# A change to a kernel

A Trainium2 kernel in Tile for eight cores. Each change is traced through the code before it is run; then its result is given, and at the end why.

## The inputs

From the reference program:

~~~python
D_MODEL = 1024
BATCH = 1
SEQ = 256
DEPTH = 2
D_FF = 2816
FFN_RESIDUAL = 0.5
SSD_HEADS = 16
SSD_HEAD_DIM = 64
D_SSM = SSD_HEADS * SSD_HEAD_DIM
SSD_GROUPS = 2
D_STATE = 128
CONV_WIDTH = 4
CHUNK = 128
CONV_CH = D_SSM + 2 * SSD_GROUPS * D_STATE
POOL_WINDOWS = (2, 4, 8, 16)
POOL_GROUP = 256
D_POOL = POOL_GROUP * len(POOL_WINDOWS)
IN_PROJ = D_SSM + CONV_CH + SSD_HEADS + D_POOL
D_MIX_EVEN = D_SSM + D_POOL
ATTN_HEADS = 16
ATTN_KV_HEADS = 4
ATTN_GROUP = ATTN_HEADS // ATTN_KV_HEADS
ATTN_HEAD_DIM = 64
WINDOW = 128
BLOCK = 128
QKV_DIM = (ATTN_HEADS + 2 * ATTN_KV_HEADS) * ATTN_HEAD_DIM
MEM_LEN = 256
MEM_HEADS = 4
MEM_HEAD_DIM = D_MODEL // MEM_HEADS
EPS = 1e-6
N_EVEN = (DEPTH + 1) // 2
N_ODD = DEPTH // 2
kernel_name = "hybrid_ssd_pool_swa_macaron_trunk"
~~~

The reference program's inputs, by name, type and shape, before any split over the cores:

~~~text
x: bfloat16 [1, 256, 1024]
mem: bfloat16 [1, 256, 1024]
mem_norm: bfloat16 [1024]
mem_wkv: bfloat16 [1024, 2048]
mem_knorm: bfloat16 [256]
ffn1_norm: bfloat16 [2, 1024]
ffn1_wi: bfloat16 [2, 1024, 5632]
ffn1_wo: bfloat16 [2, 2816, 1024]
mix_norm: bfloat16 [2, 1024]
ssd_in_proj: bfloat16 [1, 1024, 3600]
ssd_conv_w: bfloat16 [1, 4, 1536]
ssd_conv_b: bfloat16 [1, 1536]
ssd_dt_bias: bfloat16 [1, 16]
ssd_a_log: bfloat16 [1, 16]
ssd_d: bfloat16 [1, 16]
ssd_norm: bfloat16 [1, 1024]
pool_w: bfloat16 [1, 4, 256, 256]
pool_scale: bfloat16 [1, 1024]
even_out_proj: bfloat16 [1, 2048, 1024]
attn_wqkv: bfloat16 [1, 1024, 1536]
attn_bqkv: bfloat16 [1, 1536]
attn_qnorm: bfloat16 [1, 64]
attn_knorm: bfloat16 [1, 64]
attn_sinks: bfloat16 [1, 16]
attn_wo: bfloat16 [1, 1024, 1024]
attn_bo: bfloat16 [1, 1024]
xattn_norm: bfloat16 [2, 1024]
xattn_wq: bfloat16 [2, 1024, 1024]
xattn_qnorm: bfloat16 [2, 256]
xattn_wo: bfloat16 [2, 1024, 1024]
ffn2_norm: bfloat16 [2, 1024]
ffn2_wi: bfloat16 [2, 1024, 5632]
ffn2_wo: bfloat16 [2, 2816, 1024]
~~~

## The kernel

This version passes the check below. Parts that the changes do not touch are left out, as marked.

~~~python
import ml_dtypes
import numpy as np
import concourse.bass as bass
from concourse import mybir
BF = mybir.dt.bfloat16
HF = mybir.dt.float16
F32 = mybir.dt.float32
AF = mybir.ActivationFunctionType
OP = mybir.AluOpType
X_AX = mybir.AxisListType.X
GROUPS = [list(range(8))]
EPS = 1e-6
LOW = -41.0
ALL = ("core_a", "core_b", "hbm")
QUAD = ("core_a", "core_b")
def input_shard_spec():
    return {
        "ffn1_wo": (None, ALL, None),
        "ffn2_wo": (None, ALL, None),
        "ssd_dt_bias": (None, ALL),
        "ssd_a_log": (None, ALL),
        "ssd_d": (None, ALL),
        "ssd_norm": (None, ALL),
        "pool_w": (None, QUAD, "hbm", None),
        "pool_scale": (None, QUAD),
        "attn_sinks": (None, ALL),
        "attn_wo": (None, ALL, None),
        "xattn_wq": (None, None, QUAD),
        "xattn_wo": (None, ALL, None),
    }
def _tables():
    t = np.arange(128)
    ident = np.eye(128, dtype=np.float32)
# ... lines 34 to 57 left out
def kernel(tc, ins, outs):
    nc = tc.nc
    out = outs[0]
    sy, ve, ac, pe, gp = nc.sync, nc.vector, nc.scalar, nc.tensor, nc.gpsimd
# ... lines 62 to 70 left out
    with contextlib.ExitStack() as st:
        cp = st.enter_context(tc.sbuf_pool(name="const", bufs=1))
        wp = st.enter_context(tc.sbuf_pool(name="wts", bufs=1))
        ffp = st.enter_context(tc.sbuf_pool(name="ffw", bufs=3))
        xp = st.enter_context(tc.sbuf_pool(name="xch", bufs=1))
        kp = st.enter_context(tc.sbuf_pool(name="work", bufs=2))
        psA = st.enter_context(tc.psum_pool(name="psA", bufs=4))
        psO = st.enter_context(tc.psum_pool(name="psO", bufs=2))
        psR = st.enter_context(tc.psum_pool(name="psR", bufs=2))
        ac.preload_act_table_set("natural_log_exp_and_others")
        cbf = cp.tile([128, 160], BF, name="cbf")
        xin = [kp.tile([128, 1024], BF, name="xin") for _ in range(2)]
        cf = cp.tile([128, 272], F32, name="cf")
        G = cp.tile([80, 128], BF, name="G")
        ac.dma_start(out=xin[0][:], in_=ins["x"][0][0:128, :])
        ac.dma_start(out=cbf[:], in_=c_bf[:, :])
        for i, n in enumerate(("ffn1_norm", "mix_norm", "xattn_norm", "ffn2_norm")):
            ac.dma_start(out=G[16 * i : 16 * i + 16, :], in_=ins[n][:, :].rearrange("l (k p) -> (l k) p", p=128))
        ac.dma_start(out=G[64:72, :], in_=ins["mem_norm"][:].rearrange("(k p) -> k p", p=128))
        ac.dma_start(out=G[72:80, :], in_=ins["attn_bo"][0].rearrange("(k p) -> k p", p=128))
        ac.dma_start(out=xin[1][:], in_=ins["x"][0][128:256, :])
        ac.dma_start(out=cf[:], in_=c_f32[:, :])
        pid = sy.partition_id()
        wi_t, wo_t = {}, {}
        def load_wi(key, name, l, split=1, after=None):
            wi = ffp.tile([128, 2, 8, 352], BF, name="wi")
            gate(wi[0:1, 0, 0, 0:1], after)
            n = 8 // split
            for s in range(split):
                for g in range(2):
                    sy.dma_start(
                        out=wi[:, g, s * n : s * n + n, :],
                        in_=ins[name + "_wi"][l].rearrange("(k p) c -> p k c", p=128)[
                            :, s * n : s * n + n, bass.ds(pid * 352 + g * 2816, 352)
                        ],
                    )
            wi_t[key] = wi
        def load_wo(key, name, l, after=None):
            wo = ffp.tile([128, 3, 1024], BF, name="wo")
            gate(wo[0:1, 0, 0:1], after)
            src = ins[name + "_wo"][l]
            sy.dma_start(out=wo[:, 0:2, :], in_=src[0:256, :].rearrange("(k p) c -> p k c", p=128))
            sy.dma_start(out=wo[0:96, 2, :], in_=src[256:352, :])
            wo_t[key] = wo
        def gate(dst, after):
            if after is not None:
                ve.tensor_copy(dst, after)
        load_wi(0, "ffn1", 0, split=2)
        xo = kp.tile([32, 1024], BF, name="xo", tag="junk", bufs=1)
        for h in range(2):
            sy.dma_start(out=xo[16 * h : 16 * h + 16, :], in_=ins["x"][0][bass.ds(pid * 16 + 128 * h, 16), :])
        load_wo(0, "ffn1", 0)
        gid = pid // 4
        hid = pid // 2
        win = ffp.tile([128, 8, 642], BF, name="win", tag="wi")
        wsrc = ins["ssd_in_proj"][0].rearrange("(k p) c -> p k c", p=128)
        for dst, o, n in (
            (0, gid * 128 + 2048, 128),
            (128, gid * 128 + 2304, 128),
            (256, pid * 128 + 1024, 128),
            (640, pid * 2 + 2560, 2),
            (384, pid * 128, 128),
            (512, pid * 128 + 2576, 128),
        ):
            sy.dma_start(out=win[:, :, dst : dst + n], in_=wsrc[:, :, bass.ds(o, n)])
        rows = []
        V = cp.tile([32, 128], BF, name="V")
        def vrows(n, src):
            i = len(rows)
            rows.extend([0] * n)
            sy.dma_start(out=V[i : i + n, :], in_=src)
            return i
        cw, cb = ins["ssd_conv_w"][0], ins["ssd_conv_b"]
        offs = [gid * 128 + 1024, gid * 128 + 1280, pid * 128]
        i_cw = [vrows(4, cw[:, bass.ds(o, 128)]) for o in offs]
        i_cb = [vrows(1, cb[:, bass.ds(o, 128)]) for o in offs]
        i_sn = vrows(1, ins["ssd_norm"][:, :])
        i_ps = vrows(2, ins["pool_scale"][:, :].rearrange("o (k p) -> (o k) p", p=128))
        i_kn = vrows(2, ins["mem_knorm"][:].rearrange("(k p) -> k p", p=128))
        i_qn = vrows(4, ins["xattn_qnorm"][:, :].rearrange("l (k p) -> (l k) p", p=128))
        i_aq = len(rows)
        rows.extend([0, 0])
        for j, n in enumerate(("attn_qnorm", "attn_knorm")):
            for d in range(2):
                sy.dma_start(out=V[i_aq + j : i_aq + j + 1, 64 * d : 64 * d + 64], in_=ins[n][:, :])
        nv = len(rows)
        R = cp.tile([1, 264], BF, name="R")
        for i, n in enumerate(("ssd_dt_bias", "ssd_a_log", "attn_sinks", "ssd_d")):
            sy.dma_start(out=R[:, 2 * i : 2 * i + 2], in_=ins[n][:, :])
        bq = ins["attn_bqkv"]
        sy.dma_start(out=R[:, 8:136], in_=bq[:, bass.ds(pid * 128, 128)])
        sy.dma_start(out=R[:, 136:200], in_=bq[:, bass.ds(hid * 64 + 1024, 64)])
        sy.dma_start(out=R[:, 200:264], in_=bq[:, bass.ds(hid * 64 + 1280, 64)])
        pm = cp.tile([128, 3, 128], F32, name="pm")
        sy.dma_start(out=pm[:], in_=c_pool[bass.ds(pid, 1), :, :, :].rearrange("o p a b -> (o p) a b"))
        gm = cp.tile([128, 8], F32, name="gm")
        sy.dma_start(out=gm[:], in_=c_gmask[bass.ds(pid, 1), :, :].rearrange("o p a -> (o p) a"))
        pw = wp.tile([128, 256], BF, name="pw")
        sy.dma_start(out=pw[:], in_=ins["pool_w"][0][0])
        chf = cp.tile([128, 128], HF, name="chf")
        sy.dma_start(out=chf[:], in_=c_hf[:, :])
        identh = chf[:]
        identb, sumb, sumhb = cbf[:, 0:128], cbf[:, 128:144], cbf[:, 144:160]
        identf, trif, sumf = cf[:, 0:128], cf[:, 128:256], cf[:, 256:272]
        memt, W = [], {}
        def load_mem(after):
            wmix = ffp.tile([128, 3, 1024], BF, name="wmix", tag="wo")
            wkv = wp.tile([128, 8, 384], BF, name="wkv", tag="wq", bufs=2)
            for h in range(2):
                memt.append(kp.tile([128, 1024], BF, name="memt", tag="xin"))
# ... lines 181 to 192 left out
        def load_x(l, after):
            wq = wp.tile([128, 8, 256], BF, name=f"wq{l}", tag="wq", bufs=2)
            gate(wq[0:1, 0, 0:1], after)
            sy.dma_start(out=wq[:], in_=ins["xattn_wq"][l].rearrange("(k p) c -> p k c", p=128))
            wxo = wp.tile([128, 1024], BF, name=f"wxo{l}", tag="wxo", bufs=2)
            sy.dma_start(out=wxo[:], in_=ins["xattn_wo"][l])
            wq_t.append(wq)
            wxo_t.append(wxo)
        def load_swa(after):
            wqkv = wp.tile([128, 8, 256], BF, name="wqkv", tag="wq", bufs=2)
            asrc = ins["attn_wqkv"][0].rearrange("(k p) c -> p k c", p=128)
            gate(wqkv[0:1, 0, 0:1], after)
            for dst, o, n in ((0, pid * 128, 128), (128, hid * 64 + 1024, 64), (192, hid * 64 + 1280, 64)):
                sy.dma_start(out=wqkv[:, :, dst : dst + n], in_=asrc[:, :, bass.ds(o, n)])
            ab = cp.tile([128, 2, 256], F32, name="ab")
            sy.dma_start(out=ab[:], in_=c_alibi[bass.ds(pid, 1), :, :, :].rearrange("o p a b -> (o p) a b"))
            wao = wp.tile([128, 1024], BF, name="wao", tag="wxo", bufs=2)
            sy.dma_start(out=wao[:], in_=ins["attn_wo"][0])
            W.update(wqkv=wqkv, wao=wao, ab=ab)
        ones_b = cp.tile([128, 128], BF, name="ones_b")
        ve.memset(ones_b[:], 1.0)
        ones_f = cp.tile([128, 128], F32, name="ones_f")
        gp.memset(ones_f[:], 1.0)
        epst = cp.tile([128, 1], F32, name="epst")
        ve.memset(epst[:], EPS)
        def rsqrt(dst, src, scale, tmp_shape):
            t = kp.tile(tmp_shape, F32, name="rsq%d" % tmp_shape[1])
            ac.activation(t[:], src, AF.Ln, bias=epst[0 : tmp_shape[0], :], scale=scale)
            ac.activation(dst, t[:], AF.Exp, scale=-0.5)
        ps = psR.tile([128, 80], BF, name="pr")
        pe.transpose(ps[:], G[:], identb[0:80, 0:80])
        gT = cp.tile([128, 80], F32, name="gT")
        ve.tensor_copy(gT[:], ps[:])
        def gain(i):
            return gT[:, 8 * i : 8 * i + 8]
        g_ffn1 = [gain(0), gain(1)]
        g_mix = [gain(2), gain(3)]
        g_xat = [gain(4), gain(5)]
        g_ffn2 = [gain(6), gain(7)]
        g_mem, bo_T = gain(8), gain(9)
        Xr = []
        ps = psR.tile([128, 8, 32], BF, name="pr")
        for k in range(8):
            pe.transpose(ps[:, k, :], xo[:, 128 * k : 128 * k + 128], identb[0:32, 0:32])
        for h in range(2):
            X = cp.tile([128, 8, 16], F32, name=f"X{h}")
            ve.tensor_copy(X[:], ps[:, :, 16 * h : 16 * h + 16])
            Xr.append(X)
        def norm_T(src, g, dst):
            for c in range(2):
                pt = psA.tile([128, 4, 128], BF, name="pa")
                for k in range(4):
                    pe.transpose(pt[:, k, :], src[:, 512 * c + 128 * k : 512 * c + 128 * k + 128], identb)
                xg = kp.tile([128, 4, 128], F32, name="xg0")
                ve.tensor_tensor(
                    xg[:], pt[:], g[:, 4 * c : 4 * c + 4].unsqueeze(2).to_broadcast([128, 4, 128]), op=OP.mult
                )
                hi = dst[:, :, 0, 4 * c : 4 * c + 4].rearrange("p t k -> p k t")
                ac.copy(hi, xg[:])
                ve.tensor_tensor(dst[:, :, 1, 4 * c : 4 * c + 4].rearrange("p t k -> p k t"), xg[:], hi, op=OP.subtract)
            junk = kp.tile([128, 1024], BF, name="junk", bufs=1)
            ss = kp.tile([128, 1], F32, name="ss")
            ac.activation(junk[:], src, AF.Square, accum_out=ss[:])
            rs = kp.tile([128, 1], F32, name="rs")
            rsqrt(rs[:], ss[:], 1.0 / 1024, [128, 1])
            return rs
        hT0, rsrow = [], []
        for h in range(2):
            t = kp.tile([128, 128, 2, 8], BF, name="mT")
            rs = norm_T(xin[h][:], g_ffn1[0], t[:])
            rb_ = kp.tile([128, 128], F32, name="rsb")
            ve.tensor_copy(rb_[:], rs[:].to_broadcast([128, 128]))
            pr = psR.tile([128, 128], F32, name="pr")
            pe.matmul(pr[:], rb_[:], identf, start=True, stop=True)
            rw = cp.tile([128, 128], F32, name=f"rsrow{h}")
            ve.tensor_copy(rw[:], pr[:])
            rsrow.append(rw)
            hT0.append(t)
        a32 = [xp.tile([128, 1024], F32, name=f"ra32_{h}") for h in range(2)]
        ah = [xp.tile([128, 1024], HF, name=f"rah_{h}") for h in range(2)]
        ab_ = [[xp.tile([128, 1024], BF, name=f"rab{b}_{h}") for h in range(2)] for b in range(2)]
        a2a = [a32, a32, ah, ab_[0], ab_[1], ab_[0], ab_[1], ab_[0]]
        g2 = [xp.tile([128, 128, 2, 8], BF, name=f"rg2_{h}") for h in range(2)]
        g1 = [[xp.tile([128, 128, 1, 8], HF, name=f"rg{b}_{h}") for h in range(2)] for b in range(2)]
        agt = [g2, g2, g1[0], g1[1], g1[0], g1[1], g1[0]]
        sst = [xp.tile([128, 8, 1], F32, name=f"rs_{h}") for h in range(2)]
        fin = ab_[1]
        shared = [t[:] for r in (a32, ah, ab_[0], ab_[1], g2, g1[0], g1[1]) for t in r]
        shared += [t[:] for t in sst]
        cc = st.enter_context(
            tc.collective(replica_groups=GROUPS, shared_outs=shared, sems=34)
        )
        sem_i = [0]
        def xchg(dst, src, **pat):
            s = cc.sems[sem_i[0]]
            sem_i[0] += 1
            inc = cc.remote_dma_broadcast_einops(dst, src, remote_sem=s, **pat)
            cc.wait_inc(s, inc, acquire=[dst], expected_ns=1700)
        def evac_send(b, h, po, scalar=None):
            dst = a2a[b][h]
            snd = kp.tile([128, 1024], dst.dtype, name="snd%d" % mybir.dt.size(dst.dtype), bufs=4 // mybir.dt.size(dst.dtype))
            if scalar is None:
                ac.copy(snd[:, 0:512], po[0][:])
                ve.tensor_copy(snd[:, 512:1024], po[1][:])
            else:
                ac.activation(snd[:, 0:512], po[0][:], AF.Copy, scale=scalar)
                ve.tensor_scalar(snd[:, 512:1024], po[1][:], scalar, None, op0=OP.mult)
            xchg(dst[:], snd[:], rearrange="R (S t) f -> S (R t) f")
        def reduce_send(b, h, c, g, extra=None):
            X, ra, hT = Xr[h], a2a[b][h], agt[b][h]
            fine = b < 2
            pr = psR.tile([128, 8, 16], F32, name="pr")
            for k in range(8):
                pe.matmul(pr[:, k, :], ra[:, 128 * k : 128 * k + 128], sumf if fine else sumb, start=True, stop=True)
            ve.scalar_tensor_tensor(X[:], pr[:], c, X[:], op0=OP.mult, op1=OP.add)
            p2 = psR.tile([128, 16], F32, name="pr")
            if fine:
                sq = kp.tile([128, 8, 16], F32, name="sqf")
                ac.activation(sq[:], X[:], AF.Square)
                s1 = kp.tile([128, 16], F32, name="sqs")
                ve.tensor_reduce(s1[:], sq[:].rearrange("p k t -> p t k"), axis=X_AX, op=OP.add)
                pe.matmul(p2[:], ones_f[:], s1[:], start=True, stop=True)
            else:
                sq = kp.tile([128, 8, 16], BF, name="sq")
                ac.activation(sq[:], X[:], AF.Square)
                for k in range(8):
                    pe.matmul(p2[:], ones_b[:], sq[:, k, :], start=k == 0, stop=k == 7)
            xg = kp.tile([128, 8, 16], F32, name="xg")
            ve.tensor_tensor(xg[:], X[:], g.unsqueeze(2).to_broadcast([128, 8, 16]), op=OP.mult)
            rr = kp.tile([128, 16], F32, name="rr")
            rsqrt(rr[:], p2[:], 1.0 / 1024, [128, 16])
            rrb = rr[:].unsqueeze(1).to_broadcast([128, 8, 16])
            if fine:
                hs = kp.tile([128, 16, 2, 8], BF, name="hs2")
                ve.tensor_tensor(xg[:], xg[:], rrb, op=OP.mult)
                hi = hs[:, :, 0, :].rearrange("p t k -> p k t")
                ac.copy(hi, xg[:])
                ve.tensor_tensor(hs[:, :, 1, :].rearrange("p t k -> p k t"), xg[:], hi, op=OP.subtract)
                xchg(
                    hT[:].rearrange("p (r t) s k -> p r t (s k)", r=8),
                    hs[:].rearrange("p t s k -> p t (s k)"),
                    repeat="R p t k -> S p R t k",
                )
            else:
                hs = kp.tile([128, 16, 8], HF, name="hs")
                ve.tensor_tensor(hs[:].rearrange("p t k -> p k t"), xg[:], rrb, op=OP.mult)
                xchg(hT[:].rearrange("p (r t) s k -> p r t (s k)", r=8), hs[:], repeat="R p t k -> S p R t k")
            if extra is not None:
                ve.tensor_tensor(X[:], X[:], extra.unsqueeze(2).to_broadcast([128, 8, 16]), op=OP.add)
            return hT
        def proj(o, hT, w, hstat):
            ks = [(q, k) for q in range(hT.shape[2]) for k in range(8)]
            for i, (q, k) in enumerate(ks):
                a, b_ = (hT[:, :, q, k], w(k)) if hstat else (w(k), hT[:, :, q, k])
                pe.matmul(o, a, b_, start=i == 0, stop=i == len(ks) - 1)
        def sigmoid_(a):
            ac.activation(a, a, AF.Exp, scale=-1.0)
            ac.activation(a, a, AF.Ln, bias=1.0)
            ac.activation(a, a, AF.Exp, scale=-1.0)
        def out_proj(lhs, rhs, nk, tag="po", pool=None):
            banks = [(pool or psO).tile([128, 512], F32, name=tag) for _ in range(2)]
            for k in range(nk):
                for i in range(2):
                    pe.matmul(
                        banks[i][:], lhs(k), rhs(k)[:, 512 * i : 512 * i + 512], start=k == 0, stop=k == nk - 1
                    )
            return banks
        def ffn(key, hT, b, h, rw=None):
            wi, wo = wi_t[key], wo_t[key]
            fine = rw is not None
            hd = kp.tile([128, 3, 128], BF, name="hd")
            lo = kp.tile([128, 3, 128], BF, name="hdl") if fine else None
            for j in range(3):
                pp = psA.tile([128, 2, 128], F32, name="pa")
                m = (128, 128, 96)[j]
                for g in range(2):
                    proj(pp[0:m, g, :], hT, lambda k: wi[:, g, k, 128 * j : 128 * j + m], False)
                gct = kp.tile([128, 128], F32, name="gc", bufs=3)
                gut = kp.tile([128, 128], F32, name="gu", bufs=3)
                g, u, gc, gu, hj = pp[0:m, 0, :], pp[0:m, 1, :], gct[0:m, :], gut[0:m, :], hd[0:m, j, :]
                if fine:
                    ve.tensor_tensor(gc, g, rw[0:m, :], op=OP.mult)
                    ve.tensor_scalar(gc, gc, LOW, None, op0=OP.max)
                    ve.tensor_tensor(gu, u, rw[0:m, :], op=OP.mult)
                    ve.tensor_tensor(gu, gu, gc, op=OP.mult)
                    sigmoid_(gc)
                    ve.tensor_tensor(gu, gu, gc, op=OP.mult)
                    ac.copy(hj, gu)
                    ve.tensor_tensor(lo[0:m, j, :], gu, hj, op=OP.subtract)
                else:
                    ve.tensor_scalar(gc, g, LOW, None, op0=OP.max)
                    ve.tensor_tensor(gu, u, gc, op=OP.mult)
                    sigmoid_(gc)
                    ve.tensor_tensor(hj, gu, gc, op=OP.mult)
            kk = (128, 128, 96)
            terms = [(t, k) for k in range(3) for t in ((hd, lo) if fine else (hd,))]
            po = out_proj(
                lambda i: terms[i][0][0 : kk[terms[i][1]], terms[i][1], :],
                lambda i: wo[0 : kk[terms[i][1]], terms[i][1], :],
                len(terms),
            )
            evac_send(b, h, po)
        mix = {}
        def mix_consts():
            pv = psR.tile([128, 32], BF, name="pr")
            pe.transpose(pv[:, 0:nv], V[0:nv, :], identb[0:nv, 0:nv])
            vT = cp.tile([128, 32], F32, name="vT")
            ve.tensor_copy(vT[:, 0:nv], pv[:, 0:nv])
            pb = psA.tile([128, 264], F32, name="pa")
            pe.matmul(pb[:], ones_b[0:1, :], R[:], start=True, stop=True)
            rb = cp.tile([128, 264], F32, name="rb")
            ve.tensor_copy(rb[:], pb[:])
            av = cp.tile([128, 2], F32, name="av")
            ac.activation(av[:], rb[:, 2:4], AF.Exp)
            ve.tensor_scalar(av[:], av[:], -1.0, None, op0=OP.mult)
            dv = cp.tile([128, 1], F32, name="dv")
            ve.tensor_copy(dv[0:64, :], rb[0:64, 6:7])
            ve.tensor_copy(dv[64:128, :], rb[64:128, 7:8])
            dg = cp.tile([128, 12, 128], BF, name="dg")
            for j in range(3):
                for t in range(4):
                    ve.tensor_scalar(
                        dg[:, 4 * j + t, :], identb, vT[:, i_cw[j] + t : i_cw[j] + t + 1], None, op0=OP.mult
                    )
            qg = cp.tile([128, 4], F32, name="qg")
            ve.tensor_scalar(qg[:], vT[:, i_qn : i_qn + 4], 1.0 / 16, None, op0=OP.mult)
            aqg = cp.tile([128, 1], F32, name="aqg")
            ve.tensor_scalar(aqg[:], vT[:, i_aq : i_aq + 1], 1.0 / 8, None, op0=OP.mult)
            U = cp.tile([128, 2, 3, 259], BF, name="U")
            gp.memset(U[:, :, :, 0:3], 0.0)
            pwf = cp.tile([128, 256], F32, name="pwf")
            ve.tensor_copy(pwf[:], pw[:])
            mix.update(vT=vT, rb=rb, av=av, dv=dv, dg=dg, qg=qg, aqg=aqg, U=U, us=[], pwf=pwf)
        def ssd(hT, b, h):
            vT, rb, U, dg = mix["vT"], mix["rb"], mix["U"], mix["dg"]
            c0 = slice(3 + 128 * h, 131 + 128 * h)
            for js in ((0, 1), (2,)):
                pA = psA.tile([128, len(js), 128], F32, name="pa")
                for i, j in enumerate(js):
                    proj(pA[:, i, :], hT, lambda k: win[:, k, 128 * j : 128 * j + 128], False)
                sl = slice(js[0], js[-1] + 1)
                ac.copy(U[:, 0, sl, c0], pA[:])
                ve.tensor_tensor(U[:, 1, sl, c0], pA[:], U[:, 0, sl, c0], op=OP.subtract)
            pB = psA.tile([128, 512], F32, name="pa")
# ... lines 437 to 439 left out
            dv_ = kp.tile([128, 2], F32, name="dt_v")
            ve.tensor_tensor(dv_[:], pB[:, 256:258], rb[:, 0:2], op=OP.add)
            zx = kp.tile([128, 2, 128], F32, name="zx")
            ve.tensor_scalar(zx[:, 0, :], pB[:, 0:128], LOW, None, op0=OP.max)
            us = cp.tile([128, 128], F32, name=f"us{h}")
            ve.tensor_copy(us[:], pB[:, 128:256])
            mix["us"].append(us)
            dn = kp.tile([128, 2], F32, name="dt_n")
# ... lines 448 to 450 left out
            dt = kp.tile([128, 2], F32, name="dt")
            ve.scalar_tensor_tensor(dt[:], dv_[:], 0.0, dn[:], op0=OP.max, op1=OP.add)
            adt = kp.tile([128, 2], F32, name="adt")
            ve.tensor_tensor(adt[:], dt[:], mix["av"][:], op=OP.mult)
            adb = kp.tile([128, 2, 128], F32, name="adb")
            ve.tensor_copy(adb[:], adt[:].unsqueeze(2).to_broadcast([128, 2, 128]))
            xbc = kp.tile([128, 3, 128], F32, name="xbc")
            sgx = kp.tile([128, 2, 128], F32, name="sgx")
            for js in ((0, 1), (2,)):
                pC = psA.tile([128, len(js), 128], F32, name="pa")
# ... lines 461 to 476 left out
                sv = kp.tile([128, 2, 128], F32, name="sgv")
# ... lines 478 to 482 left out
                else:
                    ve.tensor_tensor(xbc[:, 2, :], v[:, 1, :], sv[:, 1, :], op=OP.mult)
                    sz = kp.tile([128, 128], F32, name="sz")
                    ve.tensor_tensor(sz[:], v[:, 0, :], sv[:, 0, :], op=OP.mult)
            BT, CT, xsT = xbc[:, 0, :], xbc[:, 1, :], xbc[:, 2, :]
            pD = psA.tile([128, 260], F32, name="pa")
# ... lines 489 to 492 left out
            acs = kp.tile([128, 4], F32, name="acs")
            ve.tensor_copy(acs[:], pD[:, 256:260])
            sg = kp.tile([128, 2, 128], F32, name="sgm")
# ... lines 496 to 500 left out
            if h == 1:
                ea = kp.tile([128, 2, 128], F32, name="ea")
                ac.activation(ea[:], pD[:, 0:256].rearrange("p (a b) -> p a b", a=2), AF.Exp)
            pP = psA.tile([128, 128], F32, name="pa")
# ... lines 505 to 507 left out
            pl = kp.tile([128, 128], F32, name="pl")
            ac.copy(pl[:], pP[:])
            pY = psA.tile([128, 2, 128], F32, name="pa")
            for i in range(2):
                pe.matmul(pY[:, i, :], mix["pwf"][:, 128 * i : 128 * i + 128], pl[:], start=True, stop=True)
            yp = kp.tile([128, 2, 2, 128], BF, name="yp")
# ... lines 514 to 517 left out
            pE = psA.tile([128, 128], F32, name="pa")
            pe.matmul(pE[:], BT, CT, start=True, stop=True)
            cbm = kp.tile([128, 128], F32, name="cbm")
            ve.tensor_tensor(cbm[:], pE[:], trif, op=OP.mult)
            M = kp.tile([128, 2, 128], F32, name="M")
            ve.tensor_tensor(M[:], sg[:], cbm[:].unsqueeze(1).to_broadcast([128, 2, 128]), op=OP.mult)
            pX = psA.tile([128, 128], F32, name="pa")
            pe.transpose(pX[:], xsT, identf)
            xr = kp.tile([128, 128], F32, name="xr")
# ... lines 527 to 530 left out
            pF = psA.tile([128, 128], F32, name="pa")
            if h == 1:
                Cs = kp.tile([128, 2, 128], F32, name="Cs")
# ... lines 534 to 539 left out
            if h == 0:
                de = kp.tile([128, 2], F32, name="de")
                ve.tensor_tensor(de[:], acs[:, 2:4], acs[:, 0:2], op=OP.subtract)
                ac.activation(de[:], de[:], AF.Exp)
                xd = kp.tile([128, 128], F32, name="xd")
# ... lines 545 to 548 left out
                pBt = psA.tile([128, 128], F32, name="pa")
                pe.transpose(pBt[:], BT, identf)
                bt = kp.tile([128, 128], F32, name="bt")
                ac.copy(bt[:], pBt[:])
                pS = psA.tile([128, 128], F32, name="pa")
                pe.matmul(pS[:], bt[:], xd[:], start=True, stop=True)
                stt = cp.tile([128, 128], F32, name="stt")
                ac.copy(stt[:], pS[:])
                mix["st"] = stt
            yg = kp.tile([128, 128], F32, name="yg")
            ve.scalar_tensor_tensor(yg[:], xsT, mix["dv"][:], pF[:], op0=OP.mult, op1=OP.add)
            ve.tensor_tensor(yg[:], yg[:], sz[:], op=OP.mult)
            sq = kp.tile([128, 128], F32, name="ysq")
            ac.activation(sq[:], yg[:], AF.Square)
            pQ = psR.tile([128, 1], F32, name="pr")
            pe.matmul(pQ[:], sq[:], ones_f[:, 0:1], start=True, stop=True)
            s1 = kp.tile([128, 1], F32, name="s1")
            ve.tensor_copy(s1[:], pQ[:])
            xchg(sst[h][:], s1[:], repeat="R p o -> S p R o")
            yn = kp.tile([128, 2, 128], BF, name="yn")
# ... lines 569 to 572 left out
            o2 = kp.tile([128, 1024], F32, name="o2", tag="o2", bufs=1)
# ... lines 574 to 576 left out
            gs = kp.tile([128, 8], F32, name="gs")
            gr = kp.tile([128, 1], F32, name="gr")
            ve.tensor_tensor(gs[:], sst[h][:, :, 0], gm[:], op=OP.mult)
            ve.tensor_reduce(gr[:], gs[:], axis=X_AX, op=OP.add)
            rg = kp.tile([128, 1], F32, name="rg")
            rsqrt(rg[:], gr[:], 1.0, [128, 1])
            snd = kp.tile([128, 1024], F32, name="snd4", bufs=1)
# ... lines 584 to 593 left out
        def mem_pre():
            mkT = cp.tile([128, 2, 256], F32, name="mkT")
            mv = cp.tile([128, 2, 128], HF, name="mv")
            for m in range(2):
                mT = kp.tile([128, 128, 2, 8], BF, name="mT")
                rm = norm_T(memt[m][:], g_mem, mT[:])
                pk = psA.tile([128, 384], F32, name="pa")
                proj(pk[:], mT, lambda k: W["wkv"][:, k, :], True)
                kn = kp.tile([128, 256], F32, name="kn", bufs=1)
                ve.tensor_scalar(kn[:], pk[:, 0:256], rm[:], None, op0=OP.mult)
                ac.activation(mv[:, m, :], pk[:, 256:384], AF.Copy, scale=rm[:])
                jk = kp.tile([128, 256], F32, name="jk", bufs=1)
                ss = kp.tile([128, 1], F32, name="mss")
                ac.activation(jk[:], kn[:], AF.Square, accum_out=ss[:])
                rs = kp.tile([128, 1], F32, name="mrs")
                rsqrt(rs[:], ss[:], 1.0 / 256, [128, 1])
                ve.tensor_scalar(kn[:], kn[:], rs[:], None, op0=OP.mult)
                pt = psA.tile([128, 2, 128], F32, name="pa")
# ... lines 612 to 621 left out
            mkh = cp.tile([128, 2, 256], HF, name="mkh")
            ac.copy(mkh[:], mkT[:])
            mix.update(mkT=mkT, mkh=mkh, mv=mv)
        def xattn(l, hT, b, h):
            wq, wxo, mv = wq_t[l], wxo_t[l], mix["mv"]
            mkT, D, idt = (mix["mkT"], F32, identf) if l == 0 else (mix["mkh"], HF, identh)
            pq = psA.tile([128, 256], F32, name="pa")
            proj(pq[:], hT, lambda k: wq[:, k, :], True)
            qb = kp.tile([128, 256], D, name="qb%d" % l, tag="ea")
            ve.tensor_copy(qb[:], pq[:])
            jk = kp.tile([128, 256], F32, name="jk", bufs=1)
            ss = kp.tile([128, 1], F32, name="xss")
            ac.activation(jk[:], qb[:], AF.Square, accum_out=ss[:])
            rs = kp.tile([128, 1], F32, name="xrs")
            rsqrt(rs[:], ss[:], 1.0 / 256, [128, 1])
            pt = psA.tile([128, 2, 128], D, name="pa")
            for d in range(2):
                pe.transpose(pt[:, d, :], qb[:, 128 * d : 128 * d + 128], idt)
            qT = kp.tile([128, 2, 128], D, name="qT%d" % l, tag="adb")
# ... lines 641 to 644 left out
            pS = psA.tile([128, 256], F32, name="pa")
            for d in range(2):
                pe.matmul(pS[:], qT[:, d, :], mkT[:, d, :], start=d == 0, stop=d == 1)
            mx = kp.tile([128, 1], F32, name="mx")
            ve.tensor_reduce(mx[:], pS[:], axis=X_AX, op=OP.max)
            nm = kp.tile([128, 1], F32, name="nm")
            ve.tensor_scalar(nm[:], mx[:], rs[:], -1.0, op0=OP.mult, op1=OP.mult)
            p = kp.tile([128, 256], HF, name="p")
            den = kp.tile([128, 1], F32, name="den")
            ac.activation(p[:], pS[:], AF.Exp, scale=rs[:], bias=nm[:], accum_out=den[:])
            rd = kp.tile([128, 1], F32, name="rd")
            ve.reciprocal(rd[:], den[:])
            pt = psA.tile([128, 2, 128], HF, name="pa")
            for m in range(2):
                pe.transpose(pt[:, m, :], p[:, 128 * m : 128 * m + 128], identh)
            pT = kp.tile([128, 2, 128], HF, name="pT")
            ve.tensor_copy(pT[:], pt[:])
            pO = psA.tile([128, 128], F32, name="pa")
            for m in range(2):
                pe.matmul(pO[:], mv[:, m, :], pT[:, m, :], start=m == 0, stop=m == 1)
            oT = kp.tile([128, 128], HF, name="oT")
            ac.copy(oT[:], pO[:])
            po = out_proj(lambda k: oT[:], lambda k: wxo[:], 1)
            evac_send(b, h, po, scalar=rd[:])
        att = {}
        def swa(hT, b, h):
            vT, rb, ab = mix["vT"], mix["rb"], W["ab"]
            if h == 0:
                att["kT"] = cp.tile([128, 256], HF, name="kT")
                att["v"] = cp.tile([128, 2, 64], HF, name="vatt")
            kT, vv = att["kT"], att["v"]
            pq = psA.tile([128, 256], F32, name="pa")
            proj(pq[:], hT, lambda k: W["wqkv"][:, k, :], True)
            qkv = kp.tile([128, 4, 64], F32, name="qkv", tag="sgm")
            ve.tensor_tensor(qkv[:].rearrange("p a b -> p (a b)"), pq[:], rb[:, 8:264], op=OP.add)
            sq = kp.tile([128, 3, 64], F32, name="asq")
            ac.activation(sq[:], qkv[:, 0:3, :], AF.Square)
            ss = kp.tile([128, 3], F32, name="ass")
            ve.tensor_reduce(ss[:], sq[:], axis=X_AX, op=OP.add)
            rs = kp.tile([128, 3], F32, name="ars")
            rsqrt(rs[:], ss[:], 1.0 / 64, [128, 3])
            qk = kp.tile([128, 4, 64], HF, name="qk")
            ve.tensor_tensor(qk[:, 0:3, :], qkv[:, 0:3, :], rs[:].unsqueeze(2).to_broadcast([128, 3, 64]), op=OP.mult)
            ve.tensor_copy(qk[:, 3, :], qk[:, 2, :])
            ac.copy(vv[:, h, :], qkv[:, 3, :])
            pt = psA.tile([128, 2, 128], HF, name="pa")
            for d in range(2):
                pe.transpose(pt[:, d, :], qk[:, 2 * d : 2 * d + 2, :].rearrange("p a b -> p (a b)"), identh)
            qT = kp.tile([128, 128], HF, name="aqT")
            ve.tensor_scalar(qT[:], pt[:, 0, :], mix["aqg"][:], None, op0=OP.mult)
            ve.tensor_scalar(
                kT[:, 128 * h : 128 * h + 128], pt[:, 1, :], vT[:, i_aq + 1 : i_aq + 2], None, op0=OP.mult
# ... lines 697 to 699 left out
            sb = kp.tile([128, 2, 256], F32, name="sb", tag="xin")
            for i in range(2):
                r = slice(64 * i, 64 * i + 64)
                pS = psA.tile([128, 256], F32, name="pa")
                pe.matmul(pS[:, 0:n], qT[r, :], kT[r, 0:n], start=True, stop=True)
                ve.tensor_tensor(sb[:, i, 0:n], pS[:, 0:n], ab[:, i, 256 - n : 256], op=OP.add)
            mx = kp.tile([128, 2], F32, name="amx")
            ve.tensor_reduce(mx[:], sb[:, :, 0:n], axis=X_AX, op=OP.max)
            ve.tensor_tensor(mx[:], mx[:], rb[:, 4:6], op=OP.max)
            nm = kp.tile([128, 2], F32, name="anm")
            ve.tensor_scalar(nm[:], mx[:], -1.0, None, op0=OP.mult)
            es = kp.tile([128, 2], F32, name="es")
            ve.tensor_tensor(es[:], rb[:, 4:6], mx[:], op=OP.subtract)
            den = kp.tile([128, 2], F32, name="aden")
            p = kp.tile([128, 2, 256], HF, name="ap", tag="M")
# ... lines 715 to 720 left out
            rd = kp.tile([128, 2], F32, name="ard")
# ... lines 722 to 724 left out
            pt = psA.tile([128, 2, 2, 128], HF, name="pa")
# ... lines 726 to 728 left out
            pT = kp.tile([128, 2, 2, 128], HF, name="apT", tag="Cs")
            ve.tensor_copy(pT[:, :, 0:nb, :], pt[:, :, 0:nb, :])
            pO = psA.tile([128, 128], F32, name="pa")
# ... lines 732 to 736 left out
            oT = kp.tile([128, 128], HF, name="oT")
            ac.copy(oT[:], pO[:])
            po = out_proj(lambda k: oT[:], lambda k: W["wao"][:], 1)
            evac_send(b, h, po)
        def ev(t):
            return t[0:1, 0, 0, 0:1]
        nx = [None, None]
        for h in range(2):
            ffn(0, hT0[h], 0, h, rsrow[h])
            if h == 0:
                mix_consts()
            nx[h] = reduce_send(0, h, 0.5, g_mix[0])
            if h == 0:
                load_mem(ev(nx[0]))
# ... lines 751 to 768 left out
        for h in range(2):
            ffn(1, cur[h], 3, h)
            nx[h] = reduce_send(3, h, 0.5, g_ffn1[1])
        cur = list(nx)
        load_x(1, ev(cur[0]))
        for h in range(2):
            ffn(2, cur[h], 4, h)
            nx[h] = reduce_send(4, h, 0.5, g_mix[1], extra=bo_T)
        cur = list(nx)
        load_wi(3, "ffn2", 1, after=ev(cur[0]))
        load_wo(3, "ffn2", 1)
        for h in range(2):
            swa(cur[h], 5, h)
            nx[h] = reduce_send(5, h, 1.0, g_xat[1])
        cur = list(nx)
        for h in range(2):
            xattn(1, cur[h], 6, h)
            nx[h] = reduce_send(6, h, 1.0, g_ffn2[1])
        cur = list(nx)
        for h in range(2):
            ffn(3, cur[h], 7, h)
            pf = [psO.tile([16, 512], F32, name="po") for _ in range(2)]
            fo = kp.tile([16, 1024], BF, name="fo", tag="snd2")
# ... lines 792 to 802 left out
~~~

## The check

Each version is built for the chip and then run in the instruction-level simulator with its race detector on. The run must end, and the outputs must be finite and agree with the reference within bounds. A version can fail by a data race, a semaphore race, a deadlock, NaN or inf, wrong values, a read of memory that it has not written, or a refusal by the build. The simulator fills memory that was never written with NaN and refuses most reads of bytes that still belong to an earlier tile. Tile gives a tile its slot at its first write; tiles of one tag take their slots in the order in which the code first writes them, while other ready work may be reordered; a deadlock over slots is found when the kernel is built.

## Change 1, to the kernel above

~~~diff
--- before.py
+++ after.py
@@ -11,6 +11,7 @@
 GROUPS = [list(range(8))]
 EPS = 1e-6
 LOW = -41.0
+LATER = 150
 ALL = ("core_a", "core_b", "hbm")
 QUAD = ("core_a", "core_b")
 def input_shard_spec():
@@ -76,20 +77,27 @@
         kp = st.enter_context(tc.sbuf_pool(name="work", bufs=2))
         psA = st.enter_context(tc.psum_pool(name="psA", bufs=4))
         psO = st.enter_context(tc.psum_pool(name="psO", bufs=2))
-        psR = st.enter_context(tc.psum_pool(name="psR", bufs=2))
+        psR = st.enter_context(tc.psum_pool(name="psR", bufs=1))
+        psD = st.enter_context(tc.psum_pool(name="psD", bufs=1))
+        def keep_warm(lhs, src, n, later):
+            with tc.high_priority(offset=-later):
+                d = psD.tile([128, 512], F32, name="pd")
+                for _ in range(n):
+                    pe.matmul(d[:, 0 : src.shape[-1]], lhs, src, start=True, stop=True)
         ac.preload_act_table_set("natural_log_exp_and_others")
         cbf = cp.tile([128, 160], BF, name="cbf")
         xin = [kp.tile([128, 1024], BF, name="xin") for _ in range(2)]
         cf = cp.tile([128, 272], F32, name="cf")
-        G = cp.tile([80, 128], BF, name="G")
+        G = cp.tile([64, 128], BF, name="G")
+        warm_t = kp.tile([128, 512], BF, name="warm_t", tag="snd2")
+        ve.memset(warm_t[:], 1.0)
         ac.dma_start(out=xin[0][:], in_=ins["x"][0][0:128, :])
+        G0 = cp.tile([16, 128], BF, name="G0")
+        ac.dma_start(out=G0[:], in_=ins["ffn1_norm"][:, :].rearrange("l (k p) -> (l k) p", p=128))
         ac.dma_start(out=cbf[:], in_=c_bf[:, :])
-        for i, n in enumerate(("ffn1_norm", "mix_norm", "xattn_norm", "ffn2_norm")):
-            ac.dma_start(out=G[16 * i : 16 * i + 16, :], in_=ins[n][:, :].rearrange("l (k p) -> (l k) p", p=128))
-        ac.dma_start(out=G[64:72, :], in_=ins["mem_norm"][:].rearrange("(k p) -> k p", p=128))
-        ac.dma_start(out=G[72:80, :], in_=ins["attn_bo"][0].rearrange("(k p) -> k p", p=128))
         ac.dma_start(out=xin[1][:], in_=ins["x"][0][128:256, :])
         ac.dma_start(out=cf[:], in_=c_f32[:, :])
+        keep_warm(warm_t[:, 0:128], warm_t[:], 12, 0)
         pid = sy.partition_id()
         wi_t, wo_t = {}, {}
         def load_wi(key, name, l, split=1, after=None):
@@ -116,23 +124,12 @@
             if after is not None:
                 ve.tensor_copy(dst, after)
         load_wi(0, "ffn1", 0, split=2)
-        xo = kp.tile([32, 1024], BF, name="xo", tag="junk", bufs=1)
+        xo = kp.tile([32, 1024], BF, name="xo", tag="o2", bufs=1)
         for h in range(2):
             sy.dma_start(out=xo[16 * h : 16 * h + 16, :], in_=ins["x"][0][bass.ds(pid * 16 + 128 * h, 16), :])
         load_wo(0, "ffn1", 0)
         gid = pid // 4
         hid = pid // 2
-        win = ffp.tile([128, 8, 642], BF, name="win", tag="wi")
-        wsrc = ins["ssd_in_proj"][0].rearrange("(k p) c -> p k c", p=128)
-        for dst, o, n in (
-            (0, gid * 128 + 2048, 128),
-            (128, gid * 128 + 2304, 128),
-            (256, pid * 128 + 1024, 128),
-            (640, pid * 2 + 2560, 2),
-            (384, pid * 128, 128),
-            (512, pid * 128 + 2576, 128),
-        ):
-            sy.dma_start(out=win[:, :, dst : dst + n], in_=wsrc[:, :, bass.ds(o, n)])
         rows = []
         V = cp.tile([32, 128], BF, name="V")
         def vrows(n, src):
@@ -148,19 +145,25 @@
         i_ps = vrows(2, ins["pool_scale"][:, :].rearrange("o (k p) -> (o k) p", p=128))
         i_kn = vrows(2, ins["mem_knorm"][:].rearrange("(k p) -> k p", p=128))
         i_qn = vrows(4, ins["xattn_qnorm"][:, :].rearrange("l (k p) -> (l k) p", p=128))
-        i_aq = len(rows)
-        rows.extend([0, 0])
-        for j, n in enumerate(("attn_qnorm", "attn_knorm")):
-            for d in range(2):
-                sy.dma_start(out=V[i_aq + j : i_aq + j + 1, 64 * d : 64 * d + 64], in_=ins[n][:, :])
         nv = len(rows)
-        R = cp.tile([1, 264], BF, name="R")
+        R = cp.tile([1, 8], BF, name="R")
         for i, n in enumerate(("ssd_dt_bias", "ssd_a_log", "attn_sinks", "ssd_d")):
             sy.dma_start(out=R[:, 2 * i : 2 * i + 2], in_=ins[n][:, :])
-        bq = ins["attn_bqkv"]
-        sy.dma_start(out=R[:, 8:136], in_=bq[:, bass.ds(pid * 128, 128)])
-        sy.dma_start(out=R[:, 136:200], in_=bq[:, bass.ds(hid * 64 + 1024, 64)])
-        sy.dma_start(out=R[:, 200:264], in_=bq[:, bass.ds(hid * 64 + 1280, 64)])
+        for i, n in enumerate(("mix_norm", "xattn_norm", "ffn2_norm")):
+            sy.dma_start(out=G[16 * i : 16 * i + 16, :], in_=ins[n][:, :].rearrange("l (k p) -> (l k) p", p=128))
+        sy.dma_start(out=G[48:56, :], in_=ins["mem_norm"][:].rearrange("(k p) -> k p", p=128))
+        sy.dma_start(out=G[56:64, :], in_=ins["attn_bo"][0].rearrange("(k p) -> k p", p=128))
+        win = ffp.tile([128, 8, 642], BF, name="win", tag="wi")
+        wsrc = ins["ssd_in_proj"][0].rearrange("(k p) c -> p k c", p=128)
+        for dst, o, n in (
+            (0, gid * 128 + 2048, 128),
+            (128, gid * 128 + 2304, 128),
+            (256, pid * 128 + 1024, 128),
+            (640, pid * 2 + 2560, 2),
+            (384, pid * 128, 128),
+            (512, pid * 128 + 2576, 128),
+        ):
+            sy.dma_start(out=win[:, :, dst : dst + n], in_=wsrc[:, :, bass.ds(o, n)])
         pm = cp.tile([128, 3, 128], F32, name="pm")
         sy.dma_start(out=pm[:], in_=c_pool[bass.ds(pid, 1), :, :, :].rearrange("o p a b -> (o p) a b"))
         gm = cp.tile([128, 8], F32, name="gm")
@@ -204,6 +207,16 @@
             gate(wqkv[0:1, 0, 0:1], after)
             for dst, o, n in ((0, pid * 128, 128), (128, hid * 64 + 1024, 64), (192, hid * 64 + 1280, 64)):
                 sy.dma_start(out=wqkv[:, :, dst : dst + n], in_=asrc[:, :, bass.ds(o, n)])
+            Rq = cp.tile([1, 256], BF, name="Rq")
+            bq = ins["attn_bqkv"]
+            sy.dma_start(out=Rq[:, 0:128], in_=bq[:, bass.ds(pid * 128, 128)])
+            sy.dma_start(out=Rq[:, 128:192], in_=bq[:, bass.ds(hid * 64 + 1024, 64)])
+            sy.dma_start(out=Rq[:, 192:256], in_=bq[:, bass.ds(hid * 64 + 1280, 64)])
+            aqc = cp.tile([2, 128], BF, name="aqc")
+            for j, n in enumerate(("attn_qnorm", "attn_knorm")):
+                for d in range(2):
+                    sy.dma_start(out=aqc[j : j + 1, 64 * d : 64 * d + 64], in_=ins[n][:, :])
+            W.update(Rq=Rq, aqc=aqc)
             ab = cp.tile([128, 2, 256], F32, name="ab")
             sy.dma_start(out=ab[:], in_=c_alibi[bass.ds(pid, 1), :, :, :].rearrange("o p a b -> (o p) a b"))
             wao = wp.tile([128, 1024], BF, name="wao", tag="wxo", bufs=2)
@@ -219,25 +232,11 @@
             t = kp.tile(tmp_shape, F32, name="rsq%d" % tmp_shape[1])
             ac.activation(t[:], src, AF.Ln, bias=epst[0 : tmp_shape[0], :], scale=scale)
             ac.activation(dst, t[:], AF.Exp, scale=-0.5)
-        ps = psR.tile([128, 80], BF, name="pr")
-        pe.transpose(ps[:], G[:], identb[0:80, 0:80])
-        gT = cp.tile([128, 80], F32, name="gT")
-        ve.tensor_copy(gT[:], ps[:])
-        def gain(i):
-            return gT[:, 8 * i : 8 * i + 8]
-        g_ffn1 = [gain(0), gain(1)]
-        g_mix = [gain(2), gain(3)]
-        g_xat = [gain(4), gain(5)]
-        g_ffn2 = [gain(6), gain(7)]
-        g_mem, bo_T = gain(8), gain(9)
-        Xr = []
-        ps = psR.tile([128, 8, 32], BF, name="pr")
-        for k in range(8):
-            pe.transpose(ps[:, k, :], xo[:, 128 * k : 128 * k + 128], identb[0:32, 0:32])
-        for h in range(2):
-            X = cp.tile([128, 8, 16], F32, name=f"X{h}")
-            ve.tensor_copy(X[:], ps[:, :, 16 * h : 16 * h + 16])
-            Xr.append(X)
+        ps = psR.tile([128, 16], BF, name="pr")
+        pe.transpose(ps[:], G0[:], identb[0:16, 0:16])
+        gT0 = cp.tile([128, 16], F32, name="gT0")
+        ve.tensor_copy(gT0[:], ps[:])
+        g_ffn1 = [gT0[:, 0:8], gT0[:, 8:16]]
         def norm_T(src, g, dst):
             for c in range(2):
                 pt = psA.tile([128, 4, 128], BF, name="pa")
@@ -268,10 +267,28 @@
             ve.tensor_copy(rw[:], pr[:])
             rsrow.append(rw)
             hT0.append(t)
+        Xr = []
+        ps = psR.tile([128, 8, 32], BF, name="pr")
+        for k in range(8):
+            pe.transpose(ps[:, k, :], xo[:, 128 * k : 128 * k + 128], identb[0:32, 0:32])
+        for h in range(2):
+            X = cp.tile([128, 8, 16], F32, name=f"X{h}")
+            ve.tensor_copy(X[:], ps[:, :, 16 * h : 16 * h + 16])
+            Xr.append(X)
+        ps = psR.tile([128, 64], BF, name="pr")
+        pe.transpose(ps[:], G[:], identb[0:64, 0:64])
+        gT = cp.tile([128, 64], F32, name="gT")
+        ve.tensor_copy(gT[:], ps[:])
+        def gain(i):
+            return gT[:, 8 * i : 8 * i + 8]
+        g_mix = [gain(0), gain(1)]
+        g_xat = [gain(2), gain(3)]
+        g_ffn2 = [gain(4), gain(5)]
+        g_mem, bo_T = gain(6), gain(7)
         a32 = [xp.tile([128, 1024], F32, name=f"ra32_{h}") for h in range(2)]
         ah = [xp.tile([128, 1024], HF, name=f"rah_{h}") for h in range(2)]
         ab_ = [[xp.tile([128, 1024], BF, name=f"rab{b}_{h}") for h in range(2)] for b in range(2)]
-        a2a = [a32, a32, ah, ab_[0], ab_[1], ab_[0], ab_[1], ab_[0]]
+        a2a = [ah, a32, ah, ab_[0], ab_[1], ab_[0], ab_[1], ab_[0]]
         g2 = [xp.tile([128, 128, 2, 8], BF, name=f"rg2_{h}") for h in range(2)]
         g1 = [[xp.tile([128, 128, 1, 8], HF, name=f"rg{b}_{h}") for h in range(2)] for b in range(2)]
         agt = [g2, g2, g1[0], g1[1], g1[0], g1[1], g1[0]]
@@ -298,12 +315,14 @@
                 ac.activation(snd[:, 0:512], po[0][:], AF.Copy, scale=scalar)
                 ve.tensor_scalar(snd[:, 512:1024], po[1][:], scalar, None, op0=OP.mult)
             xchg(dst[:], snd[:], rearrange="R (S t) f -> S (R t) f")
+            if b > 1:
+                keep_warm(identb, snd[:, 0:512], 6, LATER)
         def reduce_send(b, h, c, g, extra=None):
             X, ra, hT = Xr[h], a2a[b][h], agt[b][h]
             fine = b < 2
             pr = psR.tile([128, 8, 16], F32, name="pr")
             for k in range(8):
-                pe.matmul(pr[:, k, :], ra[:, 128 * k : 128 * k + 128], sumf if fine else sumb, start=True, stop=True)
+                pe.matmul(pr[:, k, :], ra[:, 128 * k : 128 * k + 128], sumf if b == 1 else sumb, start=True, stop=True)
             ve.scalar_tensor_tensor(X[:], pr[:], c, X[:], op0=OP.mult, op1=OP.add)
             p2 = psR.tile([128, 16], F32, name="pr")
             if fine:
@@ -337,6 +356,7 @@
                 hs = kp.tile([128, 16, 8], HF, name="hs")
                 ve.tensor_tensor(hs[:].rearrange("p t k -> p k t"), xg[:], rrb, op=OP.mult)
                 xchg(hT[:].rearrange("p (r t) s k -> p r t (s k)", r=8), hs[:], repeat="R p t k -> S p R t k")
+                keep_warm(identb, hs[:].rearrange("p t k -> p (t k)"), 20, LATER)
             if extra is not None:
                 ve.tensor_tensor(X[:], X[:], extra.unsqueeze(2).to_broadcast([128, 8, 16]), op=OP.add)
             return hT
@@ -398,9 +418,9 @@
             pe.transpose(pv[:, 0:nv], V[0:nv, :], identb[0:nv, 0:nv])
             vT = cp.tile([128, 32], F32, name="vT")
             ve.tensor_copy(vT[:, 0:nv], pv[:, 0:nv])
-            pb = psA.tile([128, 264], F32, name="pa")
+            pb = psA.tile([128, 8], F32, name="pa")
             pe.matmul(pb[:], ones_b[0:1, :], R[:], start=True, stop=True)
-            rb = cp.tile([128, 264], F32, name="rb")
+            rb = cp.tile([128, 8], F32, name="rb")
             ve.tensor_copy(rb[:], pb[:])
             av = cp.tile([128, 2], F32, name="av")
             ac.activation(av[:], rb[:, 2:4], AF.Exp)
@@ -416,13 +436,11 @@
                     )
             qg = cp.tile([128, 4], F32, name="qg")
             ve.tensor_scalar(qg[:], vT[:, i_qn : i_qn + 4], 1.0 / 16, None, op0=OP.mult)
-            aqg = cp.tile([128, 1], F32, name="aqg")
-            ve.tensor_scalar(aqg[:], vT[:, i_aq : i_aq + 1], 1.0 / 8, None, op0=OP.mult)
             U = cp.tile([128, 2, 3, 259], BF, name="U")
             gp.memset(U[:, :, :, 0:3], 0.0)
             pwf = cp.tile([128, 256], F32, name="pwf")
             ve.tensor_copy(pwf[:], pw[:])
-            mix.update(vT=vT, rb=rb, av=av, dv=dv, dg=dg, qg=qg, aqg=aqg, U=U, us=[], pwf=pwf)
+            mix.update(vT=vT, rb=rb, av=av, dv=dv, dg=dg, qg=qg, U=U, us=[], pwf=pwf)
         def ssd(hT, b, h):
             vT, rb, U, dg = mix["vT"], mix["rb"], mix["U"], mix["dg"]
             c0 = slice(3 + 128 * h, 131 + 128 * h)
@@ -667,6 +685,18 @@
             po = out_proj(lambda k: oT[:], lambda k: wxo[:], 1)
             evac_send(b, h, po, scalar=rd[:])
         att = {}
+        def swa_consts():
+            pv = psR.tile([128, 2], BF, name="pr")
+            pe.transpose(pv[:], W["aqc"][:], identb[0:2, 0:2])
+            ag = cp.tile([128, 2], F32, name="ag")
+            ve.tensor_copy(ag[:], pv[:])
+            aqg = cp.tile([128, 1], F32, name="aqg")
+            ve.tensor_scalar(aqg[:], ag[:, 0:1], 1.0 / 8, None, op0=OP.mult)
+            pb = psA.tile([128, 256], F32, name="pa")
+            pe.matmul(pb[:], ones_b[0:1, :], W["Rq"][:], start=True, stop=True)
+            rbq = kp.tile([128, 256], F32, name="rbq", tag="kn", bufs=1)
+            ve.tensor_copy(rbq[:], pb[:])
+            att.update(ag=ag, aqg=aqg, rbq=rbq)
         def swa(hT, b, h):
             vT, rb, ab = mix["vT"], mix["rb"], W["ab"]
             if h == 0:
@@ -676,7 +706,7 @@
             pq = psA.tile([128, 256], F32, name="pa")
             proj(pq[:], hT, lambda k: W["wqkv"][:, k, :], True)
             qkv = kp.tile([128, 4, 64], F32, name="qkv", tag="sgm")
-            ve.tensor_tensor(qkv[:].rearrange("p a b -> p (a b)"), pq[:], rb[:, 8:264], op=OP.add)
+            ve.tensor_tensor(qkv[:].rearrange("p a b -> p (a b)"), pq[:], att["rbq"][:], op=OP.add)
             sq = kp.tile([128, 3, 64], F32, name="asq")
             ac.activation(sq[:], qkv[:, 0:3, :], AF.Square)
             ss = kp.tile([128, 3], F32, name="ass")
@@ -691,9 +721,9 @@
             for d in range(2):
                 pe.transpose(pt[:, d, :], qk[:, 2 * d : 2 * d + 2, :].rearrange("p a b -> p (a b)"), identh)
             qT = kp.tile([128, 128], HF, name="aqT")
-            ve.tensor_scalar(qT[:], pt[:, 0, :], mix["aqg"][:], None, op0=OP.mult)
+            ve.tensor_scalar(qT[:], pt[:, 0, :], att["aqg"][:], None, op0=OP.mult)
             ve.tensor_scalar(
-                kT[:, 128 * h : 128 * h + 128], pt[:, 1, :], vT[:, i_aq + 1 : i_aq + 2], None, op0=OP.mult
+                kT[:, 128 * h : 128 * h + 128], pt[:, 1, :], att["ag"][:, 1:2], None, op0=OP.mult
             )
             nb = h + 1
             n = 128 * nb
@@ -743,7 +773,7 @@
         nx = [None, None]
         for h in range(2):
             ffn(0, hT0[h], 0, h, rsrow[h])
-            if h == 0:
+            if h == 1:
                 mix_consts()
             nx[h] = reduce_send(0, h, 0.5, g_mix[0])
             if h == 0:
@@ -775,6 +805,7 @@
             ffn(2, cur[h], 4, h)
             nx[h] = reduce_send(4, h, 0.5, g_mix[1], extra=bo_T)
         cur = list(nx)
+        swa_consts()
         load_wi(3, "ffn2", 1, after=ev(cur[0]))
         load_wo(3, "ffn2", 1)
         for h in range(2):
~~~

### Trace

**1. Inventory, in diff order.**
- `LATER = 150` is a Python constant.
- Pools: `psR` goes from 2 buffers to 1. New `psD` (1 buffer) holds tag `pd`. `keep_warm` writes `d` and nothing reads it.
- Prologue: `G` shrinks to 64 rows, `G0` holds 16 rows, and `warm_t` takes tag `snd2`. The gain DMAs are split between queues, with 12 warm matmuls after the `G0` load.
- `xo` moves from tag `junk` to `o2`. `win` DMAs move later on the sync queue.
- `V` loses two rows. `R` shrinks to 8 columns. `G` loads go to sync.
- `load_swa` loads `Rq` and `aqc`.
- The gain and `X` transposes are split and reordered around the `hT0` loop.
- `a2a[0]` becomes `ah`. `reduce_send` picks `sumf` only for `b == 1`.
- `keep_warm` follows the sends for `b > 1` and the `hs` exchange.
- `mix_consts` loses the attention parts and moves to `h == 1`. `swa_consts` is new. `swa` reads `att`.

**2. PSUM banks.** Each pool shows one tag: `pa` 4, `po` 2, `pr` 1, `pd` 1, which is 8 banks. The largest new tile is `[128, 512]` F32, 2048 bytes, exactly one bank. PSUM has 8 banks of 2 KiB per partition. It fits.

**3. Does one `psR` slot ever need two live tiles?** In `reduce_send`, `pr` is last read by `ve.scalar_tensor_tensor(X[:], pr[:], c, X[:], ...)`. The first write of `p2` needs `sq`, made from that `X`, so `pr` can be released first. `p2` is last read by the Ln in `rsqrt(rr[:], p2[:], ...)`, which needs nothing from `psR`.
In the prologue the order is G0, rsrow 0, rsrow 1, xo, G. Each is copied out by one VectorE instruction before the next. In `mix_consts`, `pv` is read by the `vT` copy. `pQ` ends at `ve.tensor_copy(s1[:], pQ[:])`. In `swa_consts`, `pv` ends at the `ag` copy.
`out_proj` accepts a `pool`, and a call with `psR` would hold two banks at once. The printed calls use the default; calls in the left-out ssd and tail lines cannot be judged. No printed cycle exists.

**4. Do the low-priority warm matmuls make a slot cycle?** `d` k+1 needs `d` k released; `d` k needs only its operands. Trip b=2, h=0: snd, `d` (6 matmuls), then after reduction `hs`, `d` (20). Trip h=1 repeats it. `snd` for (3,0) reuses the slot of (2,0), so it waits for that `d`, which precedes it in the code. At the last trip, `fo` for h=0 takes `snd2` after snd(7,0), needing the slot of snd(6,1) and its `d`. Every wait points at earlier code, across cores too: `hs(2,0)` needs peers' snd(2,0), never a later tile. Priority only delays; no cycle.

**5. Warm operands.** `warm_t` is wholly set by `ve.memset(warm_t[:], 1.0)`; its 128 columns by 512 columns are BF. Later calls use `identb` (BF) against `snd[:, 0:512]`, HF for b=2 and BF from 3 on. The `b > 1` guard excludes F32 `a32`. A half-precision mix already occurs in the printed `oT` HF against `wxo` BF. `hs` viewed as `p (t k)` is 16·8 = 128 contiguous columns, and `src.shape[-1]` is 128. All bytes are written before: both halves of `snd`, all of `hs`. The remote DMA also only reads them. Every matmul has `start=True`, and TensorE MATMULs complete in program order, as the Trainium skill's TensorE page states, so rewriting `d` is ordered. `pd` has its own bank, so no reader collides.

**6. Tag changes.** `warm_t` is 1024 bytes in a 2048-byte slot; `snd2` asks 4 // 2 = 2 buffers, agreeing with the pool's 2. `xo` must leave `junk`, because its transposes now follow both `norm_T` calls: with one junk slot, junk's write would wait on them. Under `o2` the next tile is in `ssd`, long after. That closes it. Space: G0 256 + gT0 64 + Rq 512 + aqc 256 + ag 8, against R −512, rb −1024, gT −64: no growth before padding.

**7. Gain indices.** `G` rows: mix 0–15, xattn 16–31, ffn2 32–47, mem 48–55, bo 56–63. `gain(0..7)` cuts columns of eight: mix 0,1; xattn 2,3; ffn2 4,5; mem 6; bo 7. They agree. `G0` gives `g_ffn1` columns 0–7 and 8–15. `Xr` and `g_mix` are assigned before the first `reduce_send`. The identity slices are 16, 32 and 64 square, matching the transposes' K.

**8. `V` and `R`.** Rows: 3·4 + 3 + 1 + 2 + 2 + 4 = 24 = `nv`, and `pv[:, 0:24]` is even in count. The first 8 columns of `rb` remain: dt 0:2, a_log 2:4, sinks 4:6, d 6:8. `swa` still reads only `rb[:, 4:6]` in print. The old `i_aq` and `rb[:, 8:264]` readers are replaced.

**9. `a2a[0] = ah`: dtype and reuse.** `evac_send` takes `dst.dtype`, so snd is HF. The reduction for b=0 multiplies HF `ra` by `sumb` BF, the combination that b=2 had. For b=1, F32 meets `sumf`. No F32 is mixed with 16-bit.
Can a peer's b=2 write overtake a b=0 read of `ah[h]`? A sender's b=2 half h follows its receipt of b=1's gather for h from all cores. Each such gather needs X[h] updated at b=1, after X[h] updated at b=0, after the matmuls reading `ah[h]`. Ordered. Semaphores are unchanged in number, as `keep_warm` takes none.
Precision: each partial is rounded to fp16, about 2^-11 relative, then summed in F32 PSUM. The partial sends from b=3 on use BF, which is coarser. Whether the tighter early path tolerates it cannot be settled, but the margin looks ample.

**10. `mix_consts` at h=1.** `reduce_send` reads nothing from `mix`; `ffn` neither. `load_mem(ev(nx[0]))` receives a gather tile. The calls of `ssd` and `mem_pre` are in left-out lines; `ssd(…, 0)` needs both b=0 halves for its gather only per half, so a call inside this loop cannot be excluded by print alone. It would be unusual with `cur = list(nx)` used in the other stages.

**11. `swa_consts`.** `load_swa` must run in the left-out span, since `swa` reads `W["wqkv"]` and no later printed line calls it. So `Rq` and `aqc` exist. `Rq` covers 128 + 64 + 64 = 256 columns; `aqc` both rows, both halves. The transpose writes two BF elements per partition, an even, aligned pair, for which the PSUM page says that each element lands at its own address. The bias matmul has K=1 and N=256. `rbq` shares `kn` (one buffer): `mem_pre`'s two tiles precede it because `xattn(0)` needs `mkT`. `rbq` is held through `swa` h=1, and no later printed `kn` tile exists. `att` is updated before `swa` reads `ag`, `aqg` and `rbq`, and `swa` adds `kT` without replacing the dict.

**12. Sync queue.** `G` precedes `win`, and no slot wait stands in front of the gains. In `load_swa` the new DMAs follow `wqkv`, whose slot frees once `wkv`'s use ends, before `swa_consts`. No loop arises.

**13. Weighing.** No certain fault was found. The riskiest new access is the deferred read of `snd` and `hs`; it is closed because tile releases include those matmuls and all their slot waits point backward. Residual risks are `psR` users in left-out lines, the fp16 first exchange, and the priority call's handling of a negative offset. The forecast is a pass.

Verdict before the run: it passes the check (chance of passing: 84 in 100).

### Result

The version passed the check.

## Why change 1 passed

A near version deadlocked:

~~~text
concourse.bass_interp.DeadlockException: Deadlock detected!
Tile junk_226 (needed by I-228, InstActivation from kernel.py::254) is waiting for a slot of tag 'junk' (without tag= or offset=, a tile's tag is its name) of pool 'work' (bufs=1); all of that tag's slots are held by xo_155.
Tile pa_550 (needed by I-551, InstMatmult from kernel.py::367) is waiting for a slot of tag 'pa' (without tag= or offset=, a tile's tag is its name) of pool 'psA' (bufs=4); all of that tag's slots are held by pa_309, pa_354, pa_399, pa_505.
[cut]
~~~

From that version to this one:

~~~diff
--- before.py
+++ after.py
@@ -125,5 +125,5 @@
                 ve.tensor_copy(dst, after)
         load_wi(0, "ffn1", 0, split=2)
-        xo = kp.tile([32, 1024], BF, name="xo", tag="junk", bufs=1)
+        xo = kp.tile([32, 1024], BF, name="xo", tag="o2", bufs=1)
         for h in range(2):
             sy.dma_start(out=xo[16 * h : 16 * h + 16, :], in_=ins["x"][0][bass.ds(pid * 16 + 128 * h, 16), :])
~~~

The place that could most easily have broken is the lifetime of `xo`. The change moves its eight transposes below the `hT0` loop, and both `norm_T` calls in that loop write a `junk` tile, a tag with `bufs=1`. The line that keeps the order possible is `xo = kp.tile([32, 1024], BF, name="xo", tag="o2", bufs=1)`.

The near version left `xo` under `tag="junk"`, and its message names the blocked edge: `junk_226` waits for a slot held by `xo_155`. The rest of the cycle is likely, since the message does not print it. `xo` is released after its transposes. Those first write a `pr` tile, which comes after the `rsrow` `pr` tiles in code order. The first `rsrow` matmul needs `rb_`, hence `rs`, hence `ss`, which is the `accum_out` of the very activation that writes `junk_226`. The `pa_550` line is likely a knock-on.

The deciding rule comes from the message and the stated slot behaviour: a tile waits for its tag's slot, and tiles of one tag are first written in code order. In the earlier passing kernel the `xo` transposes stood before the loop, so `xo` could be released first. Under `o2` the next printed tile is in `ssd`, after the loop.

On a chip. No chip run of this version is shown, and a pass in the simulator leaves that open.

The trace in hindsight. The forecast was right. Step 6 decided it: `xo` "must leave `junk`" because its transposes now follow both `norm_T` calls. It stops at "junk's write would wait on them"; the edge back, through the `rsrow` `pr` tile listed in step 3, was not joined to it. One detail of step 3 is false: it says that each prologue `pr` tile is copied out by one VectorE instruction, but the `xo` tile is copied out by two, one `ve.tensor_copy(X[:], ...)` for each `h`. Both depend only on that tile's transposes, so the slot argument stands. Step 13 ranked the deferred reads of `snd` and `hs` as riskiest, while the near version broke at `xo`. Steps 3, 10, 11 and 12 lean on left-out lines for other `psR` users, the `ssd` call and the `load_swa` order. The pass settles, for the simulator, the fp16 first exchange, the `psR` doubt and the negative `offset`.

To carry over. When a tile's readers move later past another writer of the same one-buffer tag, check whether those readers now depend, also through PSUM slot order, on the tile that waits for its slot.
